# A change to a kernel

A Trainium2 kernel in Tile. Each change is traced through the code before it is run; then its result is given, and at the end why.

## The inputs

From the reference program:

~~~python
D_MODEL = 1024
BATCH = 1
SEQ = 512
DEPTH = 2
N_A_LAYERS = DEPTH // 2
N_B_LAYERS = DEPTH - N_A_LAYERS
EXPAND = 2
D_A = EXPAND * D_MODEL
POOL_WINDOWS = (2, 4, 8, 16)
N_POOL_GROUPS = len(POOL_WINDOWS)
POOL_GW = D_A // N_POOL_GROUPS
ATTN_PAIRS = ((128, 1), (512, 4), (2048, 16))
N_GROUPS = len(ATTN_PAIRS)
N_HEADS = 16
HEAD_DIM = D_MODEL // N_HEADS
D_B = N_HEADS * HEAD_DIM
BLK = 128
DN_ALPHA = (2 * DEPTH) ** 0.25
DN_BETA = (8 * DEPTH) ** -0.25
LN_EPS = 1e-5
NEG_INF = -1e30
DEPTH_2 = 1
MIX_W = 1024
CONV_K = 3
CONV_GROUPS = 8
HEAD_DIM_2 = 64
N_KV = 4
HPG = N_HEADS // N_KV
KV_W = N_KV * HEAD_DIM_2
L_CMP = 32
STRIDE_CMP = 16
CMP_HIDDEN = 128
L_SEL = 64
N_SEL_BLOCKS = 16
WINDOW = 512
Q_BLOCK = 16
CHUNK = 128
GM_GROUPS = 8
GM_GW = MIX_W // GM_GROUPS
N_BRANCH = 3
EPS = 1e-6
NEG = -1e30
A_OFF = 0
A_COLS = 4 * MIX_W
B_OFF = A_OFF + A_COLS
B_COLS = 2 * MIX_W + 6 * KV_W + 3 * N_HEADS
C_OFF = B_OFF + B_COLS
C_COLS = 3 * MIX_W
G_OFF = C_OFF + C_COLS
def setup_inputs(seed=0):
    out = dict(first_inputs(seed))
    for name, value in second_inputs(seed + 1).items():
        if name != "x":
            out[name + "_2"] = value
    for name, value in third_inputs(seed + 2).items():
        if name != "x":
            out[name + "_3"] = value
    return out
def setup_inputs(seed=0):
    import zlib
    import numpy as np
    out = dict(_drawn_inputs(seed))
    spreads = {}
    factors = {'norm2_w_3': 3.184}
    for name, (base, spread) in spreads.items():
        noise = np.random.default_rng([zlib.crc32(name.encode()), seed]).standard_normal(out[name].shape)
        drawn = base * np.exp(spread * noise) if base else spread * noise
        out[name] = __import__('jax').numpy.asarray(drawn.astype(out[name].dtype))
    for name, factor in factors.items():
        out[name] = (out[name] * factor).astype(out[name].dtype)
    return out
~~~

## The kernel

This version passes the check below. Parts that the changes do not touch are left out, as marked.

~~~python
import math
from contextlib import ExitStack
import numpy as np
import concourse.bass as bass
import concourse.tile as tile
from concourse import mybir
F32 = mybir.dt.float32
F32R = mybir.dt.float32r
I32 = mybir.dt.int32
U8 = mybir.dt.uint8
AF = mybir.ActivationFunctionType
ALU = mybir.AluOpType
AX = mybir.AxisListType
PSUM = bass.MemoryType.PSUM
P = 128
S = 512
D = 1024
NT = S // P
KT = D // P
ALPHA = 4.0 ** 0.25
LN_EPS = 1e-5
EPS = 1e-6
NEG = -1e30
POOL_W = (2, 4, 8, 16)
SLOPES_1 = [[2.0 ** (-8.0 * (g * 16 + h + 1) / 48) for h in range(16)] for g in range(3)]
SLOPES_2 = [2.0 ** (-8.0 * (h + 1) / 16) for h in range(16)]
LOG_G_MIN = -math.log(1e-6)
NF = 22
# ... lines 29 to 38 stand in the diff
OFF = 1000000
ATT0 = 120
ATT1 = 0
PVOFF2 = 0
TROFF1 = 0
# ... lines 44 to 50 stand in the diff
class K:
    def __init__(self, ctx, tc, I):
        self.tc, self.nc, self.I = tc, tc.nc, I
        self.tasks, self.cols = [], {}
        self.wlo = self.nc.vector
        ep = ctx.enter_context
        self.const = ep(tc.tile_pool(name="const", bufs=1))
        self.wp = ep(tc.tile_pool(name="wp", bufs=3))
        self.big = ep(tc.tile_pool(name="big", bufs=6))
        self.wk = ep(tc.tile_pool(name="wk", bufs=2))
        self.sm = ep(tc.tile_pool(name="sm", bufs=3))
# ... lines 62 to 65 left out
        self.dr = ep(tc.tile_pool(name="dr", bufs=1, space=bass.MemoryType.DRAM))
    def b16(self, dt=F32, shape=(P, KT, S), name="b"):
        return self.big.tile(list(shape), dt, name=name, tag="b16")
    def f(self, name, shape=(P, S), dt=F32):
        return self.wk.tile(list(shape), dt, name=name, tag="f", bufs=8)
    def qt(self, name, shape=(P, 2, S), dt=F32):
        return self.wk.tile(list(shape), dt, name=name, tag="q", bufs=2)
    def a(self, name, shape=(P, S), dt=F32):
        return self.wk.tile(list(shape), dt, name=name, tag="a", bufs=6)
    def x4(self, name, shape=(P, D), dt=F32):
        return self.wk.tile(list(shape), dt, name=name, tag="x4", bufs=6)
    def small(self, shape, tag="sm", dt=F32, bufs=None):
        return self.sm.tile(list(shape), dt, name=tag, tag=tag, bufs=bufs)
    def mm(self, shape=(P, S), name="mm"):
        return self.mmp.tile(list(shape), F32, name=name, tag="mm")
    def ps_s(self, shape=(P, S)):
        return self.sp.tile(list(shape), F32, name="S", tag="S")
    def ps_t(self, shape=(P, NT, P)):
        return self.tp.tile(list(shape), F32, name="T", tag="T")
    def ps_o(self, shape=(P, S)):
        return self.op.tile(list(shape), F32, name="O", tag="O")
    def col(self, name, shape):
        t = self.const.tile(list(shape), F32, name=name)
# ... lines 89 to 95 stand in the diff
        t = self.x4("row", (P, n))
        self.nc.sync.dma_start(out=t, in_=bass.AP(tensor=ap.tensor, offset=ap.offset, ap=[[0, P], [1, n]]))
        return t
    def wraw(self, src, kt, n):
        r = self.wp.tile([P, kt, n], F32, name="wr", tag="wr", bufs=3)
        self.nc.sync.dma_start(out=r, in_=src)
        return r
    def w(self, src, kt, n=P, offset=None):
        with self.tc.high_priority(offset=offset):
            r = self.wraw(src, kt, n)
            h = self.wp.tile([P, kt, n], F32R, name="wh", tag="wh")
            l = self.wp.tile([P, kt, n], F32R, name="wl", tag="wl")
            self.nc.scalar.activation(h, r, AF.Copy)
            self.wlo.tensor_sub(l, r, h.bitcast(F32))
        return h, l
    def split(self, hi, lo, src):
        self.nc.scalar.activation(hi, src, AF.Copy)
        self.nc.vector.tensor_sub(lo, src, hi.bitcast(F32))
    def prod_a(self, ps, w, x, kt, first=True, last=True, tok=slice(0, S), k0=0):
        mm = self.nc.tensor.matmul
        (wh, wl), (xh, xl) = w, x
        for k in range(kt):
            mm(ps, lhsT=wh[:, k], rhs=xh[:, k0 + k, tok], start=first and k == 0, stop=False)
            mm(ps, lhsT=wh[:, k], rhs=xl[:, k0 + k, tok], start=False, stop=False)
            mm(ps, lhsT=wl[:, k], rhs=xh[:, k0 + k, tok], start=False, stop=last and k == kt - 1)
    def form_a(self, src, x, kt=KT, tok=slice(0, S), n=P, w=None):
# ... lines 122 to 127 stand in the diff
        xh, xl = x
        k = k0
        n = len(ws)
        for i, (wh, wl) in enumerate(ws):
            for kk in range(kts[i]):
                st = first and i == 0 and kk == 0
                en = last and i == n - 1 and kk == kts[i] - 1
                mm(ps, lhsT=sel(xh, k), rhs=wh[:, kk], start=st, stop=False)
                mm(ps, lhsT=sel(xh, k), rhs=wl[:, kk], start=False, stop=False)
                mm(ps, lhsT=sel(xl, k), rhs=wh[:, kk], start=False, stop=en)
# ... lines 138 to 144 left out
    def form_b(self, src, x, evac, sels, kts=(4, 4), k0w=0, k0x=0, pair=True):
        ws = self.w_b(src, k0w, kts)
        n = len(sels)
        i = 0
        while i < n:
            c = 2 if pair and i + 1 < n else 1
            ps = self.mm((P, c, 256))
            for j in range(c):
                self.prod_b(ps[:, j], ws, x, sels[i + j], kts, k0=k0x)
            evac(i, c, ps)
            i += c
    def rsqrt(self, v, n, mult, eps, eng=None):
        e = eng or self.nc.vector
        def fma(out, a, b, y):
# ... lines 159 to 167 stand in the diff
        e.tensor_scalar(xc, x, -0.5 * 0.375 ** 3, 0.0, op0=ALU.mult, op1=ALU.add)
        e.tensor_mul(a, a, x)
        fma(t, a, -10.0 / 3, a)
        fma(y, t, 5.0, y)
        e.tensor_mul(a, y, y)
        e.tensor_mul(a, a, xc)
        fma(y, a, 1.5 * 0.375, y)
        return y
    def mean_rstd(self, halves, eps):
        nc = self.nc
        st = self.small((P, len(halves), 6), "bn")
        for i, h in enumerate(halves):
            nc.vector.bn_stats(st[:, i], h)
# ... lines 181 to 188 stand in the diff
    def ln_stats(self, st, j, y):
        t = self.ps_t()
        for n in range(NT):
            self.nc.tensor.transpose(t[:, n], y[:, n * P:(n + 1) * P], self.ident)
        for n in range(NT):
            self.nc.vector.bn_stats(st[:, n, j], t[:, n])
    def ln_end(self, st, eps):
        mv = self.small((P, NT, 2), "mv4", bufs=1)
        for n in range(NT):
            self.nc.vector.bn_aggr(mv[:, n], st[:, n])
# ... lines 199 to 203 left out
        self.nc.tensor.matmul(ps, lhsT=self.ones.to_broadcast([P, P]), rhs=sq, start=j == 0, stop=j == KT - 1)
# ... lines 205 to 210 left out
    def rms_acc(self, acc, j, x):
        if j == 0:
            self.nc.scalar.activation(acc, x, AF.Square)
        else:
            sq = self.f("sq", (P, x.shape[-1]))
            self.nc.scalar.activation(sq, x, AF.Square)
            self.nc.vector.tensor_add(acc, acc, sq)
    def rms_sum(self, acc, ps=None):
        if ps is None:
            ps = self.mm((P, acc.shape[-1] // P))
# ... lines 221 to 268 stand in the diff
                self.tasks.pop(0)()
    def vec(self, name, i=0):
        o = VECS[name] + i
# ... lines 272 to 284 stand in the diff
    xh, xl = k.b16(F32R, name="xh"), k.b16(F32R, name="xl")
    x = (xh, xl)
    with k.tc.high_priority(offset=FIRST):
        for j in range(8):
            nc.sync.dma_start(out=acc[:, j], in_=k.I["xT"][:, j])
            k.split(xh[:, j], xl[:, j], acc[:, j])
    return acc, x
def block1(k, ctx, w0, acc, x):
    nc, I = k.nc, k.I
    scale_a = k.col("scale_a", (P, 16))
    invc = k.col("invcnt", (P, 16))
    PADW = 16
    st = k.small((P, NT, 8, 6), "bst", bufs=1)
    for half in range(2):
        z = None
        for g in (2 * half, 2 * half + 1):
            w = POOL_W[g]
            pg = k.b16(F32R, shape=(P, 2, 4, S), name="pg")
# ... lines 303 to 347 left out
    for _ in range(CTX_AT[0]):
        next(ctx)
    return acc, h1
def ln_apply(k, l, j, a, mean, rstd, dst=None):
# ... lines 352 to 358 left out
def merge_pair(k, j, o, ml, sg, mg):
# ... lines 360 to 369 left out
    st, m, e, w = sm("st"), sm("mm", 2), sm("ew"), sm("w")
# ... lines 371 to 400 left out
def block1b(k, ctx, acc, h1, x2d):
    nc, I = k.nc, k.I
    R = k.wk.tile([P, 4, P], F32, name="R", tag="cR", bufs=1)
# ... lines 404 to 408 left out
    for j in range(8):
# ... lines 410 to 416 left out
        k.wlo = nc.vector
        q, kk = [None] * 3, [None] * 3
        ps = k.form_a(I["w_in_b"][j], h1)
# ... lines 420 to 423 left out
        ps = k.form_a(I["w_k"][j], h1)
# ... lines 425 to 429 left out
        for g in range(1, 3):
            for nm, dst, src in (("q", q, I["w_in_b"]), ("k", kk, I["w_k"])):
# ... lines 432 to 434 left out
                if nm == "q":
                    nc.scalar.activation(o, i_, AF.Copy, scale=0.125)
                else:
                    nc.vector.tensor_copy(o, i_)
                dst[g] = t
        o, ml = [], []
        for g in range(2):
            po = k.ps_o((P, 2, NT, 64))
            ml.append(k.small((P, NT, 4), f"ml{g}"))
            with k.tc.high_priority(offset=(ATT0, ATT1)[g]):
                for hh in range(2):
# ... lines 446 to 452 stand in the diff
                    for n2 in range(2):
                        sps = k.ps_s((P, 2, 256))
                        sb = k.a("sb", (P, 2, 256))
                        pe = k.a("pe", (P, 2, 256))
                        blocks = []
                        for a in range(2):
                            n = 2 * n2 + a
                            qs = slice(n * P, (n + 1) * P)
# ... lines 461 to 498 left out
        for _ in range(CTX_AT.get(j, 0)):
            next(ctx, None)
    st = k.small((P, NT, 8, 6), "bst", bufs=1)
    for j in range(8):
        ps = k.form_a(I["w_out_b"][j], mg)
        a = acc[:, j]
        nc.vector.scalar_tensor_tensor(a, a, ALPHA, ps, op0=ALU.mult, op1=ALU.add)
        k.ln_stats(st, j, a)
    for _ in range(CTX_AT[9]):
        next(ctx, None)
    mean, rstd = k.ln_end(st, LN_EPS)
    ss = k.mm()
    for j in range(8):
        ln_apply(k, 1, j, acc[:, j], mean, rstd)
        nc.sync.dma_start(out=x2d[:, j], in_=acc[:, j])
        k.rms_add(ss, j, acc[:, j])
    k.xx = k.rms_diag(ss, k.const.tile([P, NT], F32, name="xx"))
    r = k.rms_end(k.xx)
    h = k.b16(F32R, name="h2h"), k.b16(F32R, name="h2l")
    for _ in range(CTX_AT[8]):
# ... lines 519 to 526 stand in the diff
    for j in js:
        th = k.f("th")
        nc.scalar.activation(th, k.form_a(I["w_g2"][8 * i + j], hT), AF.Tanh, scale=0.5)
        ps = k.form_a(I["w_br"][i, j], y)
        if i == 0:
            nc.vector.scalar_tensor_tensor(mT[:, j], th, 1.0, ps, op0=ALU.add, op1=ALU.mult)
        else:
            nc.vector.scalar_tensor_tensor(th, th, 1.0, ps, op0=ALU.add, op1=ALU.mult)
            nc.gpsimd.tensor_add(mT[:, j], mT[:, j], th)
def branch_a(k, hT):
    nc, I = k.nc, k.I
# ... lines 538 to 541 left out
    for j in range(8):
# ... lines 543 to 548 left out
        nc.vector.tensor_scalar(c, u[:, :S], cw[:, j, 0:1], cb[:, j:j + 1], op0=ALU.mult, op1=ALU.add)
        nc.vector.scalar_tensor_tensor(c, u[:, 1:S + 1], cw[:, j, 1:2], c, op0=ALU.mult, op1=ALU.add)
        nc.vector.scalar_tensor_tensor(c, u[:, 2:], cw[:, j, 2:3], c, op0=ALU.mult, op1=ALU.add)
        nc.vector.tensor_mul(c, c, k.form_a(I["w_a2"][j], hT))
        z = k.f("cz")
        nc.scalar.activation(z, k.form_a(I["w_a2"][24 + j], hT), AF.Silu)
        nc.gpsimd.tensor_mul(c, c, z)
        k.split(y[0][:, j], y[1][:, j], c)
        yield
    m.append(k.b16(name="mT"))
# ... lines 559 to 574 stand in the diff
        nc.sync.dma_start(out=kg[:, :, 124], in_=I["pos_c" + nm])
        for tl in range(2):
            ps = k.form_a(I["w_c" + nm][tl], hT)
            for hf in range(2):
                hh = 2 * tl + hf
                v = ps[64 * hf:64 * hf + 64].rearrange("p (j m b) -> p b m j", m=8, b=2)
                for b in range(2):
                    for mh in range(2):
# ... lines 583 to 586 left out
                        else:
                            nc.scalar.activation(o, i_, AF.Copy)
        return kg
    def compress(nm, kg):
        ph = k.mm((P, 125))
        for q in range(4):
            w1 = k.wraw(I[f"w_c{nm}1"][:, 4 * q:4 * q + 4], 4, P)
            for m in range(4):
                mm_i = 4 * q + m
# ... lines 596 to 606 stand in the diff
            pk = pk.rearrange("p (a b j) -> p a b j", a=2, b=2)
            for par in range(2):
# ... lines 609 to 615 stand in the diff
                nc.tensor.matmul(pv, lhsT=hs[:, 2 * kp:2 * kp + 2].rearrange("p a b -> p (a b)"), rhs=w2, start=True, stop=True)
                for i in range(2):
                    nc.vector.tensor_copy(vbd[32 * i:32 * i + 32, kp, i], pv[32 * i:32 * i + 32])
    VV = []
    def values(b):
        t = k.x4("vs", (P, NT, 256))
        k.form_b(I["w_vs"][b], hT, lambda i, c, ps: nc.vector.tensor_copy(t[:, i:i + c], ps), nat)
        VV.append(t)
    k.wlo = nc.gpsimd if PB else nc.vector
    kg = blocks("k"), blocks("v")
    k.wlo = nc.vector
# ... lines 627 to 630 left out
    ps = k.form_a(I["w_gl"], hT, n=48)
    gt = k.f("gt", (48, S))
    nc.scalar.activation(gt, ps, AF.Copy)
# ... lines 634 to 640 stand in the diff
    ON = k.b16(shape=(P, NT, 16, 64), name="ON")
    fill = branch_a(k, hT)
    yA, mA = next(fill)
    lo, hi = slice(0, 64), slice(64, P)
    for kp in range(2):
        KK = []
        for b in range(2):
            ps = k.form_a(I["w_ks"][2 * b + kp], hT)
            kh, kl = k.x4("kh", (P, 2, S), F32R), k.x4("kl", (P, 2, S), F32R)
            for par, src in enumerate((lo, hi)):
# ... lines 651 to 656 left out
        for i in range(4):
# ... lines 658 to 663 left out
            hs = slice(8 * kp + i, 8 * kp + i + 5, 4)
# ... lines 665 to 690 left out
            for par in range(2):
                h = 8 * kp + 4 * par + i
                vs = slice(128 * kp + 64 * par, 128 * kp + 64 * par + 64)
                B = k.f("B")
# ... lines 695 to 729 left out
    for _ in fill:
# ... lines 731 to 761 left out
    for j in range(8):
# ... lines 763 to 773 left out
        k.split(y[0][:, j], y[1][:, j], c)
    branch(k, 2, y, hT, mT)
    mo = k.b16(F32R, name="moh"), k.b16(F32R, name="mol")
    for j in range(8):
        nc.scalar.activation(mo[0][:, j], mT[:, j], AF.Copy, scale=0.5)
        nc.vector.scalar_tensor_tensor(mo[1][:, j], mT[:, j], 0.5, mo[0][:, j].bitcast(F32), op0=ALU.mult, op1=ALU.subtract)
# ... lines 780 to 785 stand in the diff
    oo, uu, xu = sums[0][:, 0], sums[0][:, 1], sums[1][:, 0]
    for j in range(8):
        ps = k.form_a(I["w_out2"][j], mo)
        a = acc[:, j]
        nc.scalar.activation(a, ps, AF.Copy, scale=g[:, j:j + 1])
        k.rms_acc(oo, j, ps)
        k.rms_acc(uu, j, a)
        t = k.f("xu") if j else xu
        nc.vector.tensor_mul(t, a, res[:, j])
        if j:
            nc.vector.tensor_add(xu, xu, t)
    t = k.mm((P, 3, NT))
    for i, s in enumerate((oo, uu, xu)):
        k.rms_sum(s, t[:, i])
    r = k.rsqrt(t[:, 0], NT, 1.0 / D, EPS)
    v = k.small((P, NT), "rs_v")
    nc.vector.tensor_mul(v, t[:, 1], r)
    nc.vector.scalar_tensor_tensor(v, t[:, 2], 2.0, v, op0=ALU.mult, op1=ALU.add)
    nc.vector.tensor_mul(v, v, r)
    nc.vector.tensor_add(v, v, k.xx)
# ... lines 806 to 811 stand in the diff
        nc.vector.tensor_mul(a, a, r)
# ... lines 813 to 818 stand in the diff
    with k.tc.high_priority(offset=OFF):
        for d in range(2):
            nc.vector.tensor_scalar(t[:, d], ps2[d], -40.0, None, op0=ALU.max)
    nc.scalar.activation(sp, t, AF.Exp, scale=-1.0)
# ... lines 823 to 825 left out
def ctx_steps(k):
    nc, I = k.nc, k.I
    CT = 256
    k.ctxd = k.dr.tile([P, 8, 2, P], F32, name="ctxd")
    A, B = k.cols["Ac"], k.cols["Bc"]
    hc = k.b16(F32R, shape=(P, 2, KT, CT), name="hc")
    x = (hc[:, 0], hc[:, 1])
    ss = k.f("ss", (P, CT))
    for q in range(4):
        t = k.f("ctx", (P, 2, CT))
        nc.sync.dma_start(out=t, in_=I["ctx"][:, 2 * q:2 * q + 2])
        for j in range(2):
            k.rms_acc(ss, 2 * q + j, t[:, j])
    r = k.rms_end(k.rms_sum(ss))
    for q in range(4):
        t = k.f("ctx", (P, 2, CT))
        nc.sync.dma_start(out=t, in_=I["ctx"][:, 2 * q:2 * q + 2])
        nc.vector.tensor_mul(t, t, r[:, None, :].to_broadcast([P, 2, CT]))
        for j in range(2):
# ... lines 845 to 853 stand in the diff
        pf = k.form_a(I["w_f3"][h], x, tok=slice(0, CT))
        pb = k.form_a(I["w_f3"][8 + h], x, tok=slice(0, CT))
        w = k.x4("cx", (P, 4, CT))
        kk, nl = w[:, :2], w[:, 2:]
        decay(k, (pf, pb), kk, nl)
        one = k.ones.to_broadcast([P, CT])
        for d in range(2):
            nc.vector.tensor_tensor_scan(nl[:, d], one, nl[:, d], 0.0, op0=ALU.mult, op1=ALU.add)
        e = k.small((P, 1), "pe_c")
        nc.vector.tensor_scalar(e, nl[:, 0, CT - 1:CT], -1.0, None, op0=ALU.mult)
# ... lines 864 to 874 left out
        for d in range(2):
            for c in range(2):
                nc.tensor.matmul(po[:, d], lhsT=kn[:, 2 * d + c], rhs=vc[:, c, (h % 2) * P:(h % 2 + 1) * P], start=c == 0, stop=c == 1)
        st = kk[:, 0].rearrange("p (d i) -> p d i", i=P)
        nc.scalar.activation(st, po, AF.Copy)
        nc.sync.dma_start(out=k.ctxd[:, h], in_=st)
        yield
LEVELS = (128, 64, 32, 16, 8)
DIAG = 4
BEFORE = "c0 v0 g0 c1 v1 g1 c2 v2 g2 c3 v3 g3"
BESIDE = ("c4 h0 g4", "h1 g5", "h2", "c5 h3 g6", "h4 g7", "h5", "c6 h6 h7", "c7")
def gla_front(k, h, hT, R, rst):
    nc, I = k.nc, k.I
    pf = k.form_a(I["w_f3"][h], hT)
    pb = k.form_a(I["w_f3"][8 + h], hT)
    t, nl = k.x4("kk", (P, 2, S)), k.x4("sp", (P, 2, S))
    decay(k, (pf, pb), t, nl)
    q = k.qt("q3", (P, S))
    nc.scalar.activation(q, k.form_a(I["w_q3"][h], hT), AF.Copy)
# ... lines 894 to 899 left out
    c4 = lambda t: t.rearrange("p (c i) -> p c i", i=P)
# ... lines 901 to 903 left out
def gla_back(k, h, hT, V, R, q, tot, masks, gnw, DB, y):
    nc, I = k.nc, k.I
# ... lines 906 to 914 left out
        for T, r in ((QD, pp[:, d]), (KD, R[:, 2 * d])):
            a, b = (b8(r), pm) if d == 0 else (pm, b8(r))
            nc.vector.tensor_sub(b8(T[:, d]), a, b)
    nc.scalar.activation(QD, QD, AF.Exp, scale=-1.0)
# ... lines 919 to 931 left out
        nc.scalar.activation(E, E, AF.Exp, scale=-1.0)
# ... lines 933 to 939 left out
    A = k.f("A", (P, NT, P))
    nc.scalar.activation(A, psA, AF.Copy)
    cp = nc.vector.copy_predicated
# ... lines 943 to 949 stand in the diff
    for b in range(4):
        cp(A[sub(b), :, sub(b)], m(4, sub(b)), D[sub(b)])
    dec = k.small((P, 2, NT), "dec")
    nc.scalar.activation(dec, tot, AF.Exp)
    QI, KI = (k.a("QI"), k.a("QI")), (k.a("KI"), k.a("KI"))
    nc.scalar.activation(QI[0], pp[:, 0], AF.Exp, scale=-1.0)
    for c in range(NT):
        cs = slice(c * P, (c + 1) * P)
# ... lines 958 to 974 left out
        ps = k.ps_s((P, NT, P))
# ... lines 976 to 986 left out
    ss = k.small((P, NT), "ss4")
# ... lines 988 to 999 left out
def block3(k, hT, x3d, out):
    nc, I = k.nc, k.I
# ... lines 1002 to 1004 left out
    masks = k.const.tile([P, 5, 32], U8, name="masks")
# ... lines 1006 to 1008 left out
    gnw = k.col("gnw", (P, 1))
    dww, dwb = k.colb("dww", (P, 8, 31)), k.col("dwb", (P, 8))
    clw, clb = k.col("clw", (P, 8)), k.col("clb", (P, 8))
    nc.vector.tensor_scalar(dww, dww, 0.5, None, op0=ALU.mult)
    V = k.b16(shape=(P, NT, D), name="V3")
    cyd, gcd, ghd = (k.dr.tile([P, KT, S], F32, name=n) for n in ("cyd", "gcd", "ghd"))
# ... lines 1015 to 1025 stand in the diff
            nc.vector.scalar_tensor_tensor(c, u[:, t:t + S], dww[:, j, t:t + 1], c, op0=ALU.mult, op1=ALU.add)
        k.ln_stats(bst, j, c)
        nc.sync.dma_start(out=cyd[:, j], in_=c)
    def gate(src, j, dst):
        th = k.f("th")
        nc.scalar.activation(th, k.form_a(src[j], hT), AF.Tanh, scale=0.5)
        nc.sync.dma_start(out=dst[:, j], in_=th)
    def value(cc):
        k.form_b(I["w_i3"][cc], hT, lambda i, c, ps: nc.scalar.activation(V[:, i:i + c, cc * 256:(cc + 1) * 256], ps, AF.Copy), nat)
    def run(items):
        for it in items.split():
            n = int(it[1])
            {"c": lambda: conv(n), "v": lambda: value(n), "g": lambda: gate(I["w_gcv"], n, gcd), "h": lambda: gate(I["w_ghg"], n, ghd)}[it[0]]()
    k.wlo = nc.gpsimd if PC else nc.vector
# ... lines 1040 to 1046 stand in the diff
    k.wlo = nc.gpsimd
    st = [gla_front(k, 0, hT, R[:, 0], rst)]
    for j in range(8):
        if j < 7:
            st.append(gla_front(k, j + 1, hT, R[:, (j + 1) % 2], rst))
        with k.tc.high_priority(offset=GBOFF):
            gla_back(k, j, hT, V, R[:, j % 2], *st[j], masks, gnw, DB, y)
        run(BESIDE[j])
    k.wlo = nc.vector
    yT = k.b16(name="yT")
    for j in range(8):
        th = k.f("th")
# ... lines 1059 to 1067 left out
        nc.scalar.activation(c, c, AF.Silu, scale=clw[:, j:j + 1], bias=clb[:, j:j + 1])
        k.split(y[0][:, j], y[1][:, j], c)
    for j in range(8):
        th = k.f("th")
        nc.sync.dma_start(out=th, in_=gcd[:, j])
        nc.vector.scalar_tensor_tensor(th, th, 1.0, k.form_a(I["w_cv_out"][j], y), op0=ALU.add, op1=ALU.mult)
        nc.gpsimd.tensor_add(yT[:, j], yT[:, j], th)
    mo = k.b16(F32R, name="y3h"), k.b16(F32R, name="y3l")
    for j in range(8):
        nc.scalar.activation(mo[0][:, j], yT[:, j], AF.Copy, scale=0.5)
        nc.vector.scalar_tensor_tensor(mo[1][:, j], yT[:, j], 0.5, mo[0][:, j].bitcast(F32), op0=ALU.mult, op1=ALU.subtract)
    res = k.b16(name="x3r")
    for q in range(4):
# ... lines 1081 to 1094 stand in the diff
    ss = k.a("ss")
    def down(c0, nk, ft, j):
        ps = k.form_a(I["w_down"][j, :, c0:c0 + nk], (ft[:, 0], ft[:, 1]), kt=nk)
        a = acc[:, j]
        nc.vector.scalar_tensor_tensor(a, ps, g[:, j:j + 1], a if c0 else res[:, j], op0=ALU.mult, op1=ALU.add)
        if c0 + nk == NF:
            k.rms_acc(ss, j, a)
    todo = []
    for c0, nk in CHUNKS:
        ft = k.b16(F32R, shape=(P, 2, 4, S), name="ft")
        for jj in range(nk):
# ... lines 1106 to 1112 stand in the diff
                a, b = divmod(t, 3)
# ... lines 1114 to 1121 stand in the diff
        todo = [(c0, nk, ft, j) for j in range(8)]
    for t in todo:
        down(*t)
    r = k.rms_end(k.rms_sum(ss))
    for j in range(8):
        a = acc[:, j]
        nc.vector.scalar_tensor_tensor(a, a, fin[:, j:j + 1], r, op0=ALU.mult, op1=ALU.mult)
        nc.sync.dma_start(out=out[:, j], in_=a)
def body(tc, I, out):
    nc = tc.nc
    with ExitStack() as es:
        k = K(es, tc, I)
        w = k.w(I["w_in_a"][0], KT, offset=FIRST)
        x = load_x(k)
# ... lines 1136 to 1157 stand in the diff
    return w.reshape(k // P, P, n // P, P).transpose(2, 1, 0, 3)
# ... lines 1159 to 1167 stand in the diff
    f = np.float32
    p = np.arange(P)[:, None]
    out = {"ident": np.eye(P, dtype=f), "invcnt": np.repeat((1.0 / np.arange(1, 17, dtype=f))[None], P, 0)}
    c = np.arange(256)[None]
    rel = P + p - c
    r0 = np.where((rel >= 0) & (rel <= 128), -rel, NEG)
    c = np.arange(P)[None]
    rel = p - c
    r1 = np.where(rel >= 0, -4 * rel, NEG)
    r2 = np.where((rel >= 0) & (rel % 4 == 0), -4 * rel, NEG)
# ... lines 1178 to 1191 left out
def pack(i):
    a = {k: np.asarray(v) for k, v in i.items()}
    o = constants()
    x = a["x"][0]
    o["xT"] = x.T.reshape(KT, P, S).transpose(1, 0, 2)
    o["w_in_a"] = pack_a(a["w_in_a"][0])
    o["w_grp_a"] = np.stack([pack_a(a["w_grp_a"][0, g]) for g in range(4)])
    o["scale_a"] = cols(a["scale_a"][0])
    o["w_out_a"] = pack_a(a["w_out_a"][0])
    o["w_k"] = pack_a(a["w_kv"][:, :3072])
# ... lines 1202 to 1211 stand in the diff
    b = w[:, 4096:4096 + 3632]
    q = b[:, :1024].reshape(D, 2, 2, 4, 64).transpose(0, 1, 3, 2, 4).reshape(D, 1024)
    o["w_q2"] = pack_a(q)
    for i, n in enumerate(("w_ck", "w_cv")):
        o[n] = pack_a(b[:, 1024 + 256 * i:1280 + 256 * i])
    o["w_ks"] = pack_a(np.concatenate([b[:, 1536:1792], b[:, 2048:2304]], 1))
    o["w_vs"] = pack_b(np.concatenate([b[:, 1792:2048], b[:, 2304:2560]], 1))
    o["w_z2"] = pack_a(b[:, 2560:3584])
    o["w_gl"] = b[:, 3584:].reshape(KT, P, 48).transpose(1, 0, 2)
# ... lines 1221 to 1223 left out
    for n in ("k", "v"):
        o["pos_c" + n] = a[f"pos_c{n}_2"][0].reshape(16, P).T
        o[f"w_c{n}1"] = a[f"w_c{n}1_2"][0].reshape(16, P, P).transpose(1, 0, 2)
    o["w_ck2"] = np.concatenate([a["w_ck2_2"][0]] * 2, 1)
    o["w_cv2"] = a["w_cv2_2"][0]
    o["conv_w"] = a["conv_w_2"][0].reshape(3, 8, P).transpose(2, 1, 0)
    o["conv_b"] = cols(a["conv_b_2"][0])
    o["ln_g2"], o["ln_b2"] = a["ln_g_2"], a["ln_b_2"]
    o["w_sT"] = a["w_s_2"][0].transpose(2, 0, 1)
    o["b_s"] = a["b_s_2"][0].reshape(1, 1024)
# ... lines 1234 to 1240 stand in the diff
    o["w_f3"] = pack_a(w[:, 1024:3072])
    o["w_i3"] = pack_b(part(3))
    for i, n in ((4, "w_gg3"), (5, "w_cva"), (6, "w_cvb"), (7, "w_ghg"), (8, "w_gcv")):
        o[n] = pack_a(part(i))
    o["gnw"] = cols(a["hg_gnorm_w_3"][0])
    o["w_hg_out"], o["w_cv_out"] = pack_a(a["w_hg_out_3"][0]), pack_a(a["w_cv_out_3"][0])
    o["w_out3"] = pack_a(a["w_out_3"][0])
    o["dww"] = a["cv_dw_w_3"][0].reshape(31, 8, P).transpose(2, 1, 0)
    o["dwb"], o["clw"], o["clb"] = (cols(a[n][0]) for n in ("cv_dw_b_3", "cv_ln_w_3", "cv_ln_b_3"))
    o["w_up"], o["w_down"] = pack_a(a["w_up_3"][0]), pack_a(a["w_down_3"][0])
# ... lines 1251 to 1258 left out
    I = {n[3:]: nc.dram_tensor(n, v.shape, mybir.dt.from_np(v.dtype), kind="ExternalInput").ap() for n, v in arrays.items()}
# ... lines 1260 to 1264 left out
~~~

## The check

Each version is built for the chip and then run in the instruction-level simulator with its race detector on. The run must end, and the outputs must be finite and agree with the reference within bounds. A version can fail by a data race, a semaphore race, a deadlock, NaN or inf, wrong values, a read of memory that it has not written, or a refusal by the build. The simulator fills memory that was never written with NaN and refuses most reads of bytes that still belong to an earlier tile. Tile gives a tile its slot at its first write; tiles of one tag take their slots in the order in which the code first writes them, while other ready work may be reordered; a deadlock over slots is found when the kernel is built.

## Change 1, to the kernel above

~~~diff
--- before.py
+++ after.py
@@ -29,10 +29,18 @@
 CHUNKS = ((0, 4), (4, 4), (8, 4), (12, 4), (16, 4), (20, 2))
 PVOFF1 = 0
 CTX_J = 5
-CTX_AT = {0: 1, 7: 1, 9: 3, 8: 3}
+CTX_AT = {0: 1, 7: 1, 9: 2, 8: 2}
+CTX_LATE = 6
+LATE_AT = 0
 GBOFF = 250
 HALVES = (slice(0, 64), slice(64, P)), (slice(64, P), slice(0, 64))
 FIRST = 1000000
+NCUT = 5
+NQ = 4
+CMOD = 2, 3, 3
+CONVCUT = 1
+CPOOL = 1
+CUT = slice(0, S // 2), slice(S // 2, S)
 PG = 1
 PB = 1
 PC = 1
@@ -44,7 +52,7 @@
 TROFF2 = 0
 VECS, NVEC = {}, 0
 for _n, _c in (("ln_g", 2), ("ln_b", 2), ("b_ada", 3), ("g_pre", 1), ("g_post", 1), ("b_mod", 6),
-               ("norm1_w", 1), ("norm2_w", 1), ("final_w", 1), ("c2", 1), ("c3", 1), ("cc3", 1)):
+               ("norm1_w", 1), ("norm2_w", 1), ("final_w", 1)):
     VECS[_n], NVEC = NVEC, NVEC + _c
 def bcast(ap, shape):
     return ap.to_broadcast(shape)
@@ -89,7 +97,7 @@
         self.nc.sync.dma_start(out=t, in_=self.I[name])
         return t
     def colb(self, name, shape):
-        t = self.wk.tile(list(shape), F32, name=name, tag="B", bufs=4)
+        t = self.wk.tile(list(shape), F32, name=name, tag="B", bufs=3)
         self.nc.sync.dma_start(out=t, in_=self.I[name])
         return t
     def row(self, ap, n=D):
@@ -122,6 +130,13 @@
         w = w or self.w(src, kt, n)
         ps = self.mm((n, tok.stop - tok.start))
         self.prod_a(ps, w, x, kt, tok=tok)
+        return ps
+    def forms_cut(self, srcs, x):
+        ws = [self.w(s, KT) for s in srcs]
+        ps = [self.mm() for _ in srcs]
+        for tok in CUT:
+            for w, p in zip(ws, ps):
+                self.prod_a(p[:, tok], w, x, KT, tok=tok)
         return ps
     def prod_b(self, ps, ws, x, sel, kts, k0=0, first=True, last=True):
         mm = self.nc.tensor.matmul
@@ -159,9 +174,10 @@
             if eng is None:
                 e.scalar_tensor_tensor(out, a, b, y, op0=ALU.add, op1=ALU.mult)
             else:
+                u = self.small((P, n), "rs_u", bufs=2)
                 e.tensor_scalar(u, a, b, 0.0, op0=ALU.add, op1=ALU.add)
                 e.tensor_mul(out, u, y)
-        x, y, a, t, u, xc = (self.small((P, n), "rs_" + c) for c in ("x", "y", "a", "t", "u", "c"))
+        x, y, a, t, xc = (self.small((P, n), "rs_" + c, bufs=2) for c in "xyatc")
         self.nc.vector.tensor_scalar(x, v, mult, eps, op0=ALU.mult, op1=ALU.add)
         e.tensor_scalar(y.bitcast(I32), x.bitcast(I32), -0.5, float(0x5F3759DF), op0=ALU.mult, op1=ALU.add)
         e.tensor_mul(a, y, y)
@@ -181,8 +197,9 @@
         mv = self.small((P, 2), "mv")
         nc.vector.bn_aggr(mv, st)
         return mv[:, 0:1], self.rsqrt(mv[:, 1:2], 1, 1.0, eps)
-    def bcast_tok(self, src, n=NT):
-        t = self.ps_s((P, n, P))
+    def bcast_tok(self, src, n=NT, t=None):
+        if t is None:
+            t = self.ps_s((P, n, P))
         for i in range(n):
             self.nc.tensor.transpose(t[:, i], src[:, i:i + 1].to_broadcast([P, P]), self.ident)
         return t.rearrange("p a b -> p (a b)")
@@ -221,48 +238,60 @@
         for i in range(ps.shape[-1]):
             self.nc.tensor.matmul(ps[:, i:i + 1], lhsT=acc[:, i * P:(i + 1) * P], rhs=self.ones, start=True, stop=True)
         return ps
-    def rms_end(self, ps, eng=None):
+    def rms_end(self, ps, eng=None, t=None):
         n = ps.shape[-1]
-        return self.bcast_tok(self.rsqrt(ps, n, 1.0 / D, EPS, eng), n)
-    def modulate(self, j, x, r, A, B, dst):
-        t = self.f("md")
-        self.nc.vector.scalar_tensor_tensor(t, x, A[:, j:j + 1], r, op0=ALU.mult, op1=ALU.mult)
-        self.split_add(dst, j, t, B[:, j:j + 1])
-    def split_add(self, dst, j, t, b):
-        hi = dst[0][:, j]
+        return self.bcast_tok(self.rsqrt(ps, n, 1.0 / D, EPS, eng), n, t)
+    def modulate(self, j, x, r, A, B, dst, tok=slice(0, S)):
+        t = self.f("md", (P, tok.stop - tok.start))
+        self.nc.vector.scalar_tensor_tensor(t, x[:, tok], A[:, j:j + 1], r, op0=ALU.mult, op1=ALU.mult)
+        self.split_add(dst, j, t, B[:, j:j + 1], tok)
+    def split_add(self, dst, j, t, b, tok=slice(0, S)):
+        hi = dst[0][:, j, tok]
         self.nc.scalar.activation(hi, t, AF.Identity, bias=b)
-        self.nc.vector.scalar_tensor_tensor(dst[1][:, j], t, b, hi.bitcast(F32), op0=ALU.add, op1=ALU.subtract)
-    def add_vec(self, name, w, b, i, ccol, g=None, one=False):
+        self.nc.vector.scalar_tensor_tensor(dst[1][:, j, tok], t, b, hi.bitcast(F32), op0=ALU.add, op1=ALU.subtract)
+    def halves(self, src, add, norms, finish, cut, mix, pool=True):
+        for j in range(cut):
+            add(j)
+        self.wlo = self.nc.gpsimd if pool else self.nc.vector
+        ws = [self.w(src[j], KT) for j in range(cut, 8)]
+        rest = []
+        for c, tok in enumerate(CUT):
+            for i, w in enumerate(ws):
+                add(cut + i, tok, w)
+                for _ in range(mix[i]):
+                    if rest:
+                        rest.pop(0)()
+            r = norms(c)
+            rest += [lambda j=j, tok=tok, r=r: finish(j, tok, *r) for j in range(8)]
+        for f in rest:
+            f()
+    def vec_input(self, i):
+        def load():
+            src = self.I["crow"][i]
+            self.nc.sync.dma_start(out=self.crow, in_=bass.AP(tensor=src.tensor, offset=src.offset, ap=[[0, P], [1, D]]))
+            self.nc.scalar.activation(self.crow, self.crow, AF.Silu)
+        self.tasks.append(load)
+    def add_vec(self, name, w, b, i, g=None, one=False):
         nc = self.nc
-        dst = self.cols[name] = self.const.tile([P, KT], F32, name="vec_" + name)
-        st = {}
-        def piece(t, q):
-            if q == 0:
-                st["a"] = self.a("ga")
-            a = st["a"]
-            r = self.x4("gr", (P, 2, S))
-            nc.sync.dma_start(out=r, in_=self.I[w][2 * i + t, :, 2 * q:2 * q + 2, :])
-            for j in range(2):
-                s = ccol[:, 2 * q + j:2 * q + j + 1]
-                if q + j == 0:
-                    nc.vector.tensor_scalar(a, r[:, j], s, None, op0=ALU.mult)
-                else:
-                    nc.vector.scalar_tensor_tensor(a, r[:, j], s, a, op0=ALU.mult, op1=ALU.add)
-        def done(t):
-            ps = self.mm((P, 4))
-            for q in range(4):
-                nc.tensor.matmul(ps[:, q:q + 1], lhsT=st["a"][:, q * P:(q + 1) * P], rhs=self.ones, start=True, stop=True)
-            sl = slice(4 * t, 4 * t + 4)
-            o = dst[:, sl]
-            nc.vector.tensor_add(o, ps, self.vec(b, i)[:, sl])
+        o = self.cols[name] = self.const.tile([P, KT], F32, name="vec_" + name)
+        st = []
+        def piece(j):
+            if j == 0:
+                st.append(self.small((P, KT, NQ), "vq", bufs=1))
+            r = self.x4("gr")
+            nc.sync.dma_start(out=r, in_=self.I[w][8 * i + j])
+            for q in range(NQ):
+                sl = slice(q * D // NQ, (q + 1) * D // NQ)
+                nc.vector.tensor_tensor_reduce(out=r[:, sl], in0=r[:, sl], in1=self.crow[:, sl], scale=1.0, scalar=0.0,
+                                               op0=ALU.mult, op1=ALU.add, accum_out=st[0][:, j, q:q + 1])
+        def done():
+            nc.vector.tensor_reduce(o, st[0], axis=AX.X, op=ALU.add)
+            nc.vector.tensor_add(o, o, self.vec(b, i))
             if one:
-                nc.vector.scalar_tensor_tensor(o, o, 1.0, self.vec(*g)[:, sl], op0=ALU.add, op1=ALU.mult)
+                nc.vector.scalar_tensor_tensor(o, o, 1.0, self.vec(*g), op0=ALU.add, op1=ALU.mult)
             elif g:
-                nc.vector.tensor_mul(o, o, self.vec(*g)[:, sl])
-        for t in range(2):
-            for q in range(4):
-                self.tasks.append(lambda t=t, q=q: piece(t, q))
-            self.tasks.append(lambda t=t: done(t))
+                nc.vector.tensor_mul(o, o, self.vec(*g))
+        self.tasks += [lambda j=j: piece(j) for j in range(8)] + [done]
     def bg(self, n):
         for _ in range(n):
             if self.tasks:
@@ -272,13 +301,11 @@
         return self.vecs[:, 8 * o:8 * o + 8]
     def setup(self):
         nc, c = self.nc, self.const
+        self.crow = self.wk.tile([P, D], F32, name="crow", tag="c4", bufs=1)
         self.ident = self.col("ident", (P, P))
         self.ones = c.tile([P, 1], F32, name="ones")
         nc.vector.memset(self.ones, 1.0)
         self.vecs = self.col("vecs", (P, 8 * NVEC))
-        self.sc = c.tile([P, 3, KT], F32, name="sc")
-        o = VECS["c2"]
-        nc.scalar.activation(self.sc, self.vecs[:, 8 * o:8 * o + 24].rearrange("p (a b) -> p a b", a=3), AF.Silu)
 def load_x(k):
     nc = k.nc
     acc = k.b16(name="xT")
@@ -446,7 +473,7 @@
                     h = 2 * j + hh
                     r = slice(64 * hh, 64 * hh + 64)
                     hv = (h % 4) * 64
-                    B = k.wk.tile([P, 2, P], F32, name="B", tag="B", bufs=4)
+                    B = k.wk.tile([P, 2, P], F32, name="B", tag="B", bufs=3)
                     for i in range(2):
                         nc.gpsimd.tensor_scalar(B[:, i], R[:, 2 * g + i], SLOPES_1[g + (i if g else 0)][h], 0.0, op0=ALU.mult, op1=ALU.add)
                     B = B.rearrange("p a b -> p (a b)")
@@ -519,8 +546,6 @@
         next(ctx, None)
     for j in range(8):
         k.modulate(j, acc[:, j], r, k.cols["A2"], k.cols["B2"], h)
-    for _ in ctx:
-        pass
     return h
 def branch(k, i, y, hT, mT, js=range(8)):
     nc, I = k.nc, k.I
@@ -559,16 +584,18 @@
     for j in range(8):
         branch(k, 0, y, hT, m[0], (j,))
         yield
-def block2(k, hT, x2d, x3d):
+def block2(k, ctx, hT, x2d, x3d):
     nc, I = k.nc, k.I
     nat = [lambda t, kk, n=n: t[:, kk, n * P:(n + 1) * P] for n in range(NT)]
     RS = k.wk.tile([P, S], F32, name="RS", tag="cR", bufs=1)
     nc.sync.dma_start(out=RS, in_=I["RS"])
-    RC = k.col("RC", (P, NT, 32))
+    c4 = k.wk.tile([P, 4, P], F32, name="c4", tag="c4", bufs=1)
+    RC = c4[:, 0].rearrange("p (n i) -> p n i", n=NT)
+    nc.sync.dma_start(out=RC, in_=I["RC"])
     vc0 = k.col("cvalid", (P, 1))
-    kcmp = k.const.tile([P, 2, 2, 32], F32, name="kcmp")
+    kcmp = c4[:, 1].rearrange("p (a b i) -> p a b i", a=2, b=2)
     nc.gpsimd.memset(kcmp, 0.0)
-    vbd = k.const.tile([64, 2, 2, 64], F32, name="vbd")
+    vbd = c4[:64, 2:].rearrange("p a (b i) -> p a b i", b=2)
     nc.gpsimd.memset(vbd, 0.0)
     def blocks(nm):
         kg = k.b16(shape=(P, 16, 125), name="kg")
@@ -596,11 +623,11 @@
                 nc.tensor.matmul(ph, lhsT=w1[:, m], rhs=kg[:, mm_i], start=mm_i == 0, stop=mm_i == 15)
         pb = k.small((P, 1), "pb", bufs=2)
         nc.vector.tensor_copy(pb, ph[:, 124:125])
-        hs = k.wk.tile([P, 4, 32], F32, name="hs", tag="B", bufs=4)
+        hs = k.wk.tile([P, 4, 32], F32, name="hs", tag="B", bufs=3)
         nc.vector.memset(hs, 0.0)
         nc.scalar.activation(hs[:, :, :31], ph[:, :124].rearrange("p (h j) -> p h j", h=4), AF.Silu, bias=pb)
         if nm == "k":
-            w2 = k.wk.tile([P, P], F32, name="w2", tag="B", bufs=4)
+            w2 = k.wk.tile([P, P], F32, name="w2", tag="B", bufs=3)
             nc.sync.dma_start(out=w2, in_=I["w_ck2"])
             pk = k.mm((P, P))
             nc.tensor.matmul(pk, lhsT=w2, rhs=hs.rearrange("p a b -> p (a b)"), start=True, stop=True)
@@ -609,7 +636,7 @@
                 rr = slice(64 * par, 64 * par + 64)
                 nc.vector.tensor_copy(kcmp[rr, :, par], pk[rr, :, par])
         else:
-            w2 = k.wk.tile([P, 64], F32, name="w2", tag="B", bufs=4)
+            w2 = k.wk.tile([P, 64], F32, name="w2", tag="B", bufs=3)
             nc.sync.dma_start(out=w2, in_=I["w_cv2"])
             for kp in range(2):
                 pv = k.mm((64, 64))
@@ -634,7 +661,7 @@
     tps = k.ps_t((P, NT, 48))
     for n in range(NT):
         nc.tensor.transpose(tps[:, n], gt[:, n * P:(n + 1) * P], k.ident[:48, :48])
-    gN = k.wk.tile([P, NT, 16, 3], F32, name="gN", tag="B", bufs=4)
+    gN = k.wk.tile([P, NT, 16, 3], F32, name="gN", tag="B", bufs=3)
     gv = gN.rearrange("p n h b -> p n (h b)")
     nc.scalar.activation(gv, tps, AF.Tanh, scale=0.5)
     nc.vector.tensor_scalar(gv, gv, 0.5, 0.5, op0=ALU.mult, op1=ALU.add)
@@ -780,6 +807,7 @@
     res = k.b16(name="x2r")
     for q in range(4):
         nc.sync.dma_start(out=res[:, 2 * q:2 * q + 2], in_=x2d[:, 2 * q:2 * q + 2])
+    next(ctx)
     acc = k.b16(name="acc2")
     g = k.cols["G2"]
     sums = [k.x4("sum", (P, 2, S)), k.x4("sum", (P, 2, S))]
@@ -806,6 +834,9 @@
     nc.vector.tensor_scalar(v, v, 0.0, None, op0=ALU.max)
     r = k.bcast_tok(r)
     r2 = k.rms_end(v, nc.gpsimd)
+    if LATE_AT == 0:
+        for _ in ctx:
+            pass
     h = k.b16(F32R, name="h3h"), k.b16(F32R, name="h3l")
     for j in range(8):
         a = acc[:, j]
@@ -813,6 +844,9 @@
         nc.vector.tensor_add(a, a, res[:, j])
         nc.sync.dma_start(out=x3d[:, j], in_=a)
         k.modulate(j, a, r2, k.cols["A3"], k.cols["B3"], h)
+    if LATE_AT == 1:
+        for _ in ctx:
+            pass
     return h
 def decay(k, ps2, t, sp, tp=None):
     nc = k.nc
@@ -845,9 +879,18 @@
             c = 2 * q + j
             nc.scalar.activation(t[:, j], t[:, j], AF.Identity, scale=A[:, c:c + 1], bias=B[:, c:c + 1])
         k.split(x[0][:, 2 * q:2 * q + 2], x[1][:, 2 * q:2 * q + 2], t)
+    keep = k.dr.tile([P, 2, KT, CT], F32R, name="hcd")
+    for i in range(2):
+        nc.sync.dma_start(out=keep[:, i], in_=x[i])
     yield
     sels = [lambda t, kk, n=n: t[:, kk, n * P:(n + 1) * P] for n in range(2)]
     for h in range(8):
+        if h == CTX_LATE:
+            hc = k.b16(F32R, shape=(P, 2, KT, CT), name="hc")
+            x = (hc[:, 0], hc[:, 1])
+            for i in range(2):
+                nc.sync.dma_start(out=x[i], in_=keep[:, i])
+            yield
         if h % 2 == 0:
             vc = k.qt("vc", (P, 2, 256))
             k.form_b(I["w_i3"][h // 2], x, lambda i, c, ps: nc.scalar.activation(vc[:, i:i + c], ps, AF.Copy), sels)
@@ -943,7 +986,7 @@
     m = lambda i, r=slice(0, P): masks[r, i:i + 1, :].to_broadcast([r.stop - r.start, NT, 32])
     for d in range(2):
         cp(DB[:, d], m(2 + d), psD[:, 2 + d])
-    D = k.wk.tile([P, NT, 32], F32, name="D", tag="B", bufs=4)
+    D = k.wk.tile([P, NT, 32], F32, name="D", tag="B", bufs=3)
     nc.vector.tensor_add(D, DB[:, 0], DB[:, 1])
     for i in range(2):
         cp(D, m(i), psD[:, i])
@@ -1015,11 +1058,12 @@
     bst = k.small((P, NT, 8, 6), "bst", bufs=1)
     def conv(j):
         th = k.a("th")
-        nc.scalar.activation(th, k.form_a(I["w_cvb"][j], hT), AF.Tanh, scale=0.5)
+        pb, pa = k.forms_cut((I["w_cvb"][j], I["w_cva"][j]), hT) if j < CONVCUT else (k.form_a(I["w_cvb"][j], hT), None)
+        nc.scalar.activation(th, pb, AF.Tanh, scale=0.5)
         u = k.f("uc", (P, S + 30))
         nc.gpsimd.memset(u[:, :15], 0.0)
         nc.gpsimd.memset(u[:, S + 15:], 0.0)
-        nc.vector.scalar_tensor_tensor(u[:, 15:S + 15], th, 1.0, k.form_a(I["w_cva"][j], hT), op0=ALU.add, op1=ALU.mult)
+        nc.vector.scalar_tensor_tensor(u[:, 15:S + 15], th, 1.0, pa or k.form_a(I["w_cva"][j], hT), op0=ALU.add, op1=ALU.mult)
         c = k.a("cy")
         nc.vector.tensor_scalar(c, u[:, :S], dww[:, j, 0:1], dwb[:, j:j + 1], op0=ALU.mult, op1=ALU.add)
         for t in range(1, 31):
@@ -1040,7 +1084,7 @@
     run(BEFORE[:5])
     k.wlo = nc.vector
     run(BEFORE[5:])
-    DB = k.wk.tile([P, 2, NT, 32], F32, name="DB", tag="B", bufs=4)
+    DB = k.wk.tile([P, 2, NT, 32], F32, name="DB", tag="B", bufs=3)
     nc.gpsimd.memset(DB, 0.0)
     R = k.b16(shape=(P, 2, 4, S), name="R3")
     y = k.b16(F32R, name="yhgh"), k.b16(F32R, name="yhgl")
@@ -1081,14 +1125,14 @@
         nc.sync.dma_start(out=res[:, 2 * q:2 * q + 2], in_=x3d[:, 2 * q:2 * q + 2])
     ss = k.a("ss")
     g = k.cols["gt1"]
-    for j in range(8):
-        ps = k.form_a(I["w_out3"][j], mo)
-        nc.vector.scalar_tensor_tensor(res[:, j], ps, g[:, j:j + 1], res[:, j], op0=ALU.mult, op1=ALU.add)
-        k.rms_acc(ss, j, res[:, j])
-    r = k.rms_end(k.rms_sum(ss))
     h2 = k.b16(F32R, name="h4h"), k.b16(F32R, name="h4l")
-    for j in range(8):
-        k.modulate(j, res[:, j], r, k.cols["A4"], k.cols["B4"], h2)
+    def add(j, tok=slice(0, S), w=None):
+        ps = k.form_a(I["w_out3"][j], mo, tok=tok, w=w)
+        a = res[:, j, tok]
+        nc.vector.scalar_tensor_tensor(a, ps, g[:, j:j + 1], a, op0=ALU.mult, op1=ALU.add)
+        k.rms_acc(ss[:, tok], j, a)
+    k.halves(I["w_out3"], add, lambda c: (k.rms_end(k.rms_sum(ss[:, CUT[c]])),),
+             lambda j, tok, r: k.modulate(j, res[:, j], r, k.cols["A4"], k.cols["B4"], h2, tok), NCUT, CMOD)
     fw, fb = k.colb("fdw", (P, NF, 9)), k.col("fdb", (P, NF))
     g, fin = k.cols["gt2"], k.vec("final_w")
     acc = k.b16(name="acc3")
@@ -1106,7 +1150,8 @@
             j = c0 + jj
             u = k.x4("up", (P, 10, 66))
             nc.gpsimd.memset(u, 0.0)
-            nc.scalar.activation(u[:, 1:9, 1:65], k.form_a(I["w_up"][j], h2).rearrange("p (a b) -> p a b", a=8), AF.Copy)
+            pu, pg = k.forms_cut((I["w_up"][j], I["w_up"][NF + j]), h2) if j == 0 else (k.form_a(I["w_up"][j], h2), None)
+            nc.scalar.activation(u[:, 1:9, 1:65], pu.rearrange("p (a b) -> p a b", a=8), AF.Copy)
             c = k.f("fc", (P, 8, 64))
             nc.vector.tensor_scalar(c, u[:, 0:8, 0:64], fw[:, j, 0:1], fb[:, j:j + 1], op0=ALU.mult, op1=ALU.add)
             for t in range(1, 9):
@@ -1114,8 +1159,10 @@
                 nc.vector.scalar_tensor_tensor(c, u[:, a:a + 8, b:b + 64], fw[:, j, t:t + 1], c, op0=ALU.mult, op1=ALU.add)
             c2 = c.rearrange("p a b -> p (a b)")
             nc.scalar.activation(c2, c2, AF.Gelu)
-            nc.vector.tensor_mul(c2, c2, k.form_a(I["w_up"][NF + j], h2))
+            nc.vector.tensor_mul(c2, c2, pg or k.form_a(I["w_up"][NF + j], h2))
             k.split(ft[:, 0, jj], ft[:, 1, jj], c2)
+            if j == CPOOL:
+                k.wlo = nc.vector
             for _ in range((0, 2, 3, 3)[jj] if nk == 4 else (2, 6)[jj]):
                 if todo:
                     down(*todo.pop(0))
@@ -1136,22 +1183,24 @@
         k.setup()
         x2d = k.dr.tile([P, KT, S], F32, name="x2d")
         x3d = k.dr.tile([P, KT, S], F32, name="x3d")
-        c2, c3, cc3 = (k.sc[:, i] for i in range(3))
-        for n, i, c, g in (("Bc", 0, cc3, None), ("Ac", 1, cc3, ("norm1_w",))):
-            k.add_vec(n, "w_mod", "b_mod", i, c, g, g is not None)
-        k.add_vec("B2", "w_ada", "b_ada", 0, c2)
-        k.add_vec("A2", "w_ada", "b_ada", 1, c2, ("g_pre",), True)
-        k.add_vec("G2", "w_ada", "b_ada", 2, c2, ("g_post",))
-        k.add_vec("B3", "w_mod", "b_mod", 0, c3)
-        k.add_vec("A3", "w_mod", "b_mod", 1, c3, ("norm1_w",), True)
-        k.add_vec("gt1", "w_mod", "b_mod", 2, c3)
-        k.add_vec("B4", "w_mod", "b_mod", 3, c3)
-        k.add_vec("A4", "w_mod", "b_mod", 4, c3, ("norm2_w",), True)
-        k.add_vec("gt2", "w_mod", "b_mod", 5, c3)
+        k.vec_input(0)
+        k.add_vec("Bc", "w_mod", "b_mod", 0)
+        k.add_vec("Ac", "w_mod", "b_mod", 1, ("norm1_w",), True)
+        k.vec_input(1)
+        k.add_vec("B2", "w_ada", "b_ada", 0)
+        k.add_vec("A2", "w_ada", "b_ada", 1, ("g_pre",), True)
+        k.add_vec("G2", "w_ada", "b_ada", 2, ("g_post",))
+        k.vec_input(2)
+        k.add_vec("B3", "w_mod", "b_mod", 0)
+        k.add_vec("A3", "w_mod", "b_mod", 1, ("norm1_w",), True)
+        k.add_vec("gt1", "w_mod", "b_mod", 2)
+        k.add_vec("B4", "w_mod", "b_mod", 3)
+        k.add_vec("A4", "w_mod", "b_mod", 4, ("norm2_w",), True)
+        k.add_vec("gt2", "w_mod", "b_mod", 5)
         ctx = ctx_steps(k)
         acc, h1 = block1(k, ctx, w, *x)
         h2 = block1b(k, ctx, acc, h1, x2d)
-        h3 = block2(k, h2, x2d, x3d)
+        h3 = block2(k, ctx, h2, x2d, x3d)
         block3(k, h3, x3d, out)
 def pack_a(w):
     k, n = w.shape
@@ -1159,9 +1208,8 @@
 def pack_b(w):
     k, n = w.shape
     return w.reshape(k // P, P, n // 256, 256).transpose(2, 1, 0, 3)
-def pack_c(w):
-    k, n = w.shape
-    return w.reshape(k // P, P, n // S, S).transpose(2, 1, 0, 3)
+def pack_t(w):
+    return w.T.reshape(-1, P, w.shape[0])
 def cols(v):
     return v.reshape(-1, P).T
 def constants():
@@ -1202,10 +1250,11 @@
     o["w_v"] = pack_b(a["w_kv"][:, 3072:])
     o["w_in_b"] = pack_a(a["w_in_b"][0])
     o["w_out_b"] = pack_a(a["w_out_b"][0])
-    o["w_ada"] = pack_c(a["w_ada_2"][0])
+    o["w_ada"] = pack_t(a["w_ada_2"][0])
     vs = {n: a[n + m] for n, m in (("ln_g", ""), ("ln_b", ""), ("b_ada", "_2"), ("g_pre", "_2"), ("g_post", "_2"), ("b_mod", "_3"),
                                    ("norm1_w", "_3"), ("norm2_w", "_3"))}
-    vs.update(final_w=a["final_norm_w_3"], c2=a["c_2"], c3=a["c_3"], cc3=a["c_ctx_3"])
+    vs.update(final_w=a["final_norm_w_3"])
+    o["crow"] = np.stack([a[n].reshape(D) for n in ("c_ctx_3", "c_2", "c_3")])
     o["vecs"] = np.concatenate([cols(vs[n]) for n in VECS], 1)
     w = a["w_in_2"][0]
     o["w_a2"] = pack_a(w[:, :4096])
@@ -1234,7 +1283,7 @@
     o["w_br"] = np.stack([pack_a(a["w_br_2"][0, i]) for i in range(3)])
     o["w_out2"] = pack_a(a["w_out_2"][0])
     o["ctx"] = a["ctx_3"][0].T.reshape(KT, P, 256).transpose(1, 0, 2)
-    o["w_mod"] = pack_c(a["w_mod_3"][0])
+    o["w_mod"] = pack_t(a["w_mod_3"][0])
     w = a["w_in_3"][0]
     part = lambda i: w[:, i * 1024:(i + 1) * 1024]
     o["w_q3"] = pack_a(part(0))
~~~

### Trace

1. The hunks in order.
 - Constants: `CTX_AT` goes to `9: 2, 8: 2`, and `CTX_LATE = 6`, `NCUT`, `CMOD`, `CUT` are new.
 - `VECS` loses three names.
 - Tag "B" goes from 4 slots to 3 at each printed site.
 - `forms_cut` holds two `mm` PSUM tiles, each filled by token halves.
 - `rsqrt`: `rs_*` tags get `bufs=2`, and `rs_u` is allocated inside `fma`.
 - `bcast_tok`/`rms_end` accept `t`; `modulate`/`split_add` accept `tok`.
 - `halves` is new.
 - `vec_input`/`add_vec` form the vectors with `tensor_tensor_reduce` over `crow` (wk, tag "c4", one slot) and "vq".
 - `block2` packs `RC`, `kcmp`, `vbd` into a "c4" tile and takes `ctx`.
 - `ctx_steps` saves `hc` to DRAM tile `keep` and reloads it at h = 6.
 - `block3` uses `halves` and `forms_cut`.
 - `pack_c` becomes `pack_t`, and `crow` becomes an input.

2. Do the context steps still come out to the right number? The generator yields once after preparation, once for each of h = 0..5, once more at the reload, then for h = 6 and 7. The calls are: in `block1` 1 at `CTX_J` (preparation) and 1 at its end (h 0), j = 0 1 (h 1), j = 7 1 (h 2), `CTX_AT[9]` 2 (h 3, 4), `CTX_AT[8]` 2 (h 5 and the reload). The lone `next(ctx)` in `block2` then does h 6, and `for _ in ctx` does h 7 before h3 is formed. All the steps are run. `ctxd` is complete before `block3`, which runs later in the code.

3. Is the vector arithmetic right? `pack_t` gives `w.T.reshape(-1, P, 1024)`: 48 blocks for `w_mod`, 24 for `w_ada`. `I[w][8 * i + j]` is [128, 1024], with partition p holding output column (8i+j)·128+p. `x4("gr")` is (P, 1024), which fits. The four reductions cover columns 0–255, 256–511, 512–767 and 768–1023 and fill `st[0][:, j, 0:4]`. The X-axis `tensor_reduce` of [P, 8, 4] yields [P, 8], the layout of `vec`. Every byte of "vq" is written by pieces 0..7 before `done`. Reloading `crow` for c_2 comes after the readers of c_ctx in code order, so Tile adds the wait. The values agree with the old product.

4. Can the single "c4" slot deadlock? It cannot if `crow` has no accessor after `block2`'s `RC` DMA. There are 3 + 11·9 = 102 tasks, where 11·18 = 198 existed before. The `bg` calls are in left-out lines, so the place where the last task is popped cannot be formed here. Fewer tasks with unchanged calls can only drain earlier.

5. The c4 views: `c4[:, 0]` is 128 = 4·32 for `RC`; `c4[:, 1]` is 128 = 2·2·32; `c4[:64, 2:]` is [64, 2, 128], split 2·64 for `vbd`. They are disjoint, and the memsets precede the partial copies. Shapes hold.

6. Tag "B" with three slots: in `block3`, `dww` and `DB` stay live and `D` rotates, which is three. `fdw` comes after the last convolution and the last `gla_back`. In `block2`, `hs` and `w2` finish before `gN`. The printed sites fit.

7. Now the new DRAM copy. `keep = k.dr.tile([P, 2, KT, CT], F32R, name="hcd")`, then `nc.sync.dma_start(out=keep[:, i], in_=x[i])`. `x[i]` is `hc[:, i]`, of shape [P, 8, 256], dtype `F32R`. Shapes agree. Is the operand legal on this queue? Source and destination carry the same name, float32r, so it looks like a plain copy. The Trainium skill's DMA page, under SWDGE vs HWDGE vs iDMA, says otherwise: a float32r source is read as float32, so a transfer whose destination is float32r always counts as a cast, casting belongs to GpSimd's software descriptor path only, and the split is enforced at build time. `nc.sync` is the SP queue, the hardware path. Neither side is bitcast to `F32`.

8. Does some printed line of the passing kernel show such a DMA accepted? `wraw` loads into `F32` "wr", and only `nc.scalar.activation(h, r, AF.Copy)` makes F32R. `load_x` loads `acc` as F32 and then calls `split`. `x2d`, `x3d`, `ctxd`, `cyd`, `gcd`, `ghd` are all F32. Every printed DMA has an F32 destination; F32R tiles get their data from ScalarE, VectorE or GpSimd. So `keep` is the first F32R destination on `nc.sync`. The reload, `nc.sync.dma_start(out=x[i], in_=keep[:, i])`, repeats it with an SBUF destination of F32R. Both are refused while tracing, at the first `next(ctx)`, in `block1`.

9. PSUM in `block2`: `r` and `r2` both hold "S" tiles while h 7 is traced. Whether that step needs an "S" tile lies in lines 864–874, and the "S" count lies in lines 62–65. This is undecided and would come after step 7.

10. `forms_cut`: columns 0–255 finish their accumulation before the `start` for columns 256–511 clears the bank's bits. The clear leaves data, so the first half survives. `halves`: `ws` holds 3 pairs in the three "wh"/"wl" slots, and each is used for both token halves before the next `w`. `CMOD` has three entries for `ws` of three. The second half pops 2 + 3 + 3 = 8 of `rest`, so the first half's finishes are all issued. `rs_u` in `fma` is written and read at once, so two slots serve.

11. Weighing: the F32R destination on the SP queue is certain on every schedule and is met during the build, before any simulation. The open slot questions of steps 4 and 9 are only possible and cannot be met earlier than the refused call. The arithmetic is sound. The forecast is that the build refuses the kernel at `nc.sync.dma_start(out=keep[:, i], in_=x[i])`. The remaining doubt is whether equal float32r dtypes get past the builder's check.

Verdict before the run: the build refuses it (chance of passing: 24 in 100).

### Result

The version was refused by the build.

~~~text
ValueError: only gpsimd can initiate dmas that cast (dtypes that differ, or float32r to float32r), but attempted to cast in_=AP(tensor=Tile(name='hc_2491', shape=VecI64([128, 2, 8, 256]), dtype=dt.float32r, base_partition=0, manual_sbuf_range=None, manual_base_name=None, donated_from=None), offset=0, ap=[[4096, 128], [256, 8], [1, 256]], const_val=None, runtime_checks=(), dep_tracking_offset=None) to out=AP(tensor=Tile(name='hcd_2572', shape=VecI64([128, 2, 8, 256]), dtype=dt.float32r, base_partition=0, manual_sbuf_range=None, manual_base_name=None, donated_from=None), offset=0, ap=[[4096, 128], [256, 8], [1, 256]], const_val=None, runtime_checks=(), dep_tracking_offset=None)
  line 1311, in kernel: body(tc, I, out)
  line 1201, in body: acc, h1 = block1(k, ctx, w, *x)
  line 362, in block1: next(ctx)
  line 884, in ctx_steps: nc.sync.dma_start(out=keep[:, i], in_=x[i])
~~~

## Why change 1 failed

Another version passed the same check. Against the failing version (the hunks that bear on the fault; 4 others are left out):

~~~diff
--- before.py
+++ after.py
@@ -864,6 +859,7 @@
     A, B = k.cols["Ac"], k.cols["Bc"]
     hc = k.b16(F32R, shape=(P, 2, KT, CT), name="hc")
     x = (hc[:, 0], hc[:, 1])
+    keep = k.dr.tile([P, KT, CT], F32, name="hcd")
     ss = k.f("ss", (P, CT))
     for q in range(4):
         t = k.f("ctx", (P, 2, CT))
@@ -879,17 +875,17 @@
             c = 2 * q + j
             nc.scalar.activation(t[:, j], t[:, j], AF.Identity, scale=A[:, c:c + 1], bias=B[:, c:c + 1])
         k.split(x[0][:, 2 * q:2 * q + 2], x[1][:, 2 * q:2 * q + 2], t)
-    keep = k.dr.tile([P, 2, KT, CT], F32R, name="hcd")
-    for i in range(2):
-        nc.sync.dma_start(out=keep[:, i], in_=x[i])
+        nc.sync.dma_start(out=keep[:, 2 * q:2 * q + 2], in_=t)
     yield
     sels = [lambda t, kk, n=n: t[:, kk, n * P:(n + 1) * P] for n in range(2)]
     for h in range(8):
         if h == CTX_LATE:
             hc = k.b16(F32R, shape=(P, 2, KT, CT), name="hc")
             x = (hc[:, 0], hc[:, 1])
-            for i in range(2):
-                nc.sync.dma_start(out=x[i], in_=keep[:, i])
+            for q in range(4):
+                t = k.f("ctx", (P, 2, CT))
+                nc.sync.dma_start(out=t, in_=keep[:, 2 * q:2 * q + 2])
+                k.split(x[0][:, 2 * q:2 * q + 2], x[1][:, 2 * q:2 * q + 2], t)
             yield
         if h % 2 == 0:
             vc = k.qt("vc", (P, 2, 256))
~~~

The change saves the context activations with `keep = k.dr.tile([P, 2, KT, CT], F32R, name="hcd")` and `nc.sync.dma_start(out=keep[:, i], in_=x[i])`. `x[i]` is a view of `hc`, also `F32R`, so source and destination are both float32r. The deciding rule is in the message, and the Trainium skill's DMA page agrees: a float32r source is read as float32, so a float32r destination always casts, and only GpSimd may issue a casting DMA. `nc.sync` is the SP queue. The builder raises the error while tracing the generator's first segment, at `next(ctx)` in `block1`, which runs to its first `yield`. The reload `nc.sync.dma_start(out=x[i], in_=keep[:, i])` has the same pair of dtypes but was never reached.

The repair makes `keep` an F32 tile of `[P, KT, CT]`, stores the F32 tile `t` in each trip of the `q` loop, and on reload brings F32 into `t` and calls `k.split` again. Both transfers become F32 to F32, and the high and low parts are formed anew from the saved values. That cures the fault: no dtype is merely relabelled.

On a chip. The build refuses this version, so no program exists and nothing reaches a chip.

The trace in hindsight. The forecast was right. Step 7 decided it, finding float32r on both sides of a DMA issued by `nc.sync`; step 8 contrasted the F32 destinations of the printed passing DMAs and placed the refusal at the first `next(ctx)`, in `block1`, as the message shows. Step 8 is false where it says that both transfers are refused at the first `next(ctx)`: only the store is traced there, and the reload lies in the segment for h = 6, which the build never reached. Step 8 also says that only the `AF.Copy` activation makes F32R, but in `w` the F32R tile `l` is written by `self.wlo.tensor_sub`. Step 4 miscounts the old tasks: the old `add_vec` appended 2 · (4 + 1) = 10 per vector, so there were 11 · 10 = 110 before, not 198; its conclusion stands, since 102 is still fewer. The count of 1 + 1 + 1 + 1 + 2 + 2 context calls before `block2` holds. The result settles the doubt in step 11 about equal float32r dtypes. Steps 4 and 9 left slot questions open on left-out lines; no run of this version reaches them (not run).

To carry over. When a change spills or reloads a float32r tile by DMA, check the issuing engine: float32r to float32r counts as a cast, so on `nc.sync` the build refuses it even though the dtypes match.
